# A change to a kernel

A Trainium2 kernel in raw Bass. Each change is traced through the code before it is run; then its result is given, and at the end why.

## The inputs

From the reference program:

~~~python
D_MODEL = 1024
BATCH = 1
SEQ = 256
DEPTH = 2
CTX_LEN = 256
GRID_W = 64
N_MIXERS = 4
Q_BLOCK = 128
ROPE_THETA = 10000.0
NORM_EPS = 1e-6
N_MOD = 9
D_FF = 2816
NEG_INF = -1e30
DA_QK_DIM = 64
DA_HEADS = D_MODEL // (2 * DA_QK_DIM)
DA_V_DIM = 2 * DA_QK_DIM
DA_QKV = 2 * DA_HEADS * 2 * DA_QK_DIM + DA_HEADS * DA_V_DIM
GA_HEAD_DIM = 128
GA_HEADS = D_MODEL // GA_HEAD_DIM
GA_KV_HEADS = 2
MLA_HEADS = 16
MLA_Q_RANK = 256
MLA_KV_RANK = 128
MLA_NOPE_DIM = 64
MLA_ROPE_DIM = 32
MLA_V_DIM = 64
SWA_HEAD_DIM = 64
SWA_HEADS = D_MODEL // SWA_HEAD_DIM
SWA_KV_HEADS = 2
WINDOW = 128
BAND = Q_BLOCK + 2 * WINDOW
DEPTH_2 = 1
HEAD_DIM = 64
DSA_GROUPS = ((128, 1), (512, 4), (2048, 16))
DSA_HEADS_PER_GROUP = 4
DSA_HEADS = DSA_HEADS_PER_GROUP * len(DSA_GROUPS)
MOBA_HEADS = 8
MOBA_BLOCK = 256
MOBA_TOPK = 3
MOBA_Q_CHUNK = 64
D_FF_2 = ((8 * D_MODEL // 3 + 127) // 128) * 128
DSA_WIDTH = DSA_HEADS * HEAD_DIM
MOBA_WIDTH = MOBA_HEADS * HEAD_DIM
EPS = 1e-6
NEG = -1e30
def setup_inputs(seed=0):
    out = dict(first_inputs(seed))
    for name, value in second_inputs(seed + 1).items():
        if name != "x":
            out[name + "_2"] = value
    return out
def setup_inputs(seed=0):
    import zlib
    import numpy as np
    out = dict(_drawn_inputs(seed))
    spreads = {}
    factors = {'da_subln': 4.321,
     'ga_q_norm': 8.0,
     'ga_k_norm': 8.0,
     'norm_ffn1_2': 8.0,
     'norm_mix_2': 8.0,
     'norm_ffn2_2': 23.447,
     'norm_final_2': 8.123}
    for name, (base, spread) in spreads.items():
        noise = np.random.default_rng([zlib.crc32(name.encode()), seed]).standard_normal(out[name].shape)
        drawn = base * np.exp(spread * noise) if base else spread * noise
        out[name] = __import__('jax').numpy.asarray(drawn.astype(out[name].dtype))
    for name, factor in factors.items():
        out[name] = (out[name] * factor).astype(out[name].dtype)
    return out
~~~

## The kernel

This version passes the check below. Parts that the changes do not touch are left out, as marked.

~~~python
import numpy as np
import concourse.bass as bass
import concourse.mybir as mybir
D = 1024
CH = D // 128
CTX, SEQ = 256, 256
TOK = CTX + SEQ
FULL, LAT = slice(0, TOK), slice(CTX, TOK)
DFF = 2816
FCH = DFF // 128
EPS = 1e-6
MASKED = -1e30
GRID_W = 64
THETA = 10000.0
RING = 6
AHEAD = 4
TW = 1024
DA_HEADS, DA_QK = 8, 64
GA_HEADS, GA_KV, GA_DIM = 8, 2, 128
DSA_GROUPS = ((128, 1), (512, 4), (2048, 16))
DSA_HPG = 4
MOBA_HEADS, HEAD64 = 8, 64
LAMBDA_INIT = 0.2
MODS = 9 * CH
ADA_SLOTS = 4
ADA_FIRST = 2 * CH
ADA_FREE = 4
ADA_OUT = (3, 3, 3, 3, 2, 2)
COL = {}
# ... lines 30 to 34 left out
NCOL = _at
TAB = {"ident": 0, "rot": 128, "da_cos": 256, "da_sin": 512, "ga_cos": 768, "ga_sin": 1024}
NTAB = 1280
DIST = {("dsa", 0): 0, ("dsa", 1): 384, ("moba", 0): 1152, ("moba", 1): 1280}
NDIST = 1536
def halves(tok):
    return [LAT, slice(0, CTX)] if tok == FULL else [LAT]
# ... lines 42 to 45 left out
    ada, at = {}, ADA_FIRST
# ... lines 47 to 53 left out
    out, t, f, norms, sums, gated, pieces = [], 0, 0, 0, 0, 0, 0
    for n, (kind, tok_in, tok_out, layer, part) in enumerate(spec):
# ... lines 56 to 77 left out
def out_pieces(kind, tok):
    if tok == LAT:
        return [(j, LAT, {"ffn": 4 + j % 2, "b2": j % 2, "ga": (0, 1, 4, 5)[j % 4]}[kind]) for j in range(CH)]
    first, banks = (6, (4, 5, 0, 1)) if kind == "ffn" else (2, (4, 5, 0, 1))
    tail = [(j, half) for half in halves(FULL) for j in range(first, CH)]
    return [(j, FULL, 4 + j % 2 if kind == "ffn" else j) for j in range(first)] \
        + [(j, half, banks[i % 4]) for i, (j, half) in enumerate(tail)]
def out_parts(kind):
    return [(0, 8), (8, 15), (15, 22)] if kind == "ffn" else [(0, 8)]
FILL_UNITS = 3
FILL_KEPT = {"da": 4, "ga": 2, "b2": 0}
def mixer_plan(kind, t0):
    sets, t, idx, U = [], t0, 0, 0
    def item(what, s, g, tok, **more):
        nonlocal t, idx
        it = {"what": what, "s": s, "g": g, "tok": tok, "t": t, "idx": idx, "norm": False, "rope": False, **more}
        t, idx = t + 1, idx + 1
        return it
# ... lines 96 to 104 left out
        for h in range(GA_HEADS):
            g = h // (GA_HEADS // GA_KV)
            items = []
            if h % (GA_HEADS // GA_KV) == 0:
                kv = [item("k", h, 0, FULL, norm=True, rope=True, par=g % 2), item("v", h, 0, FULL, par=g % 2)]
                items += kv
            items.append(item("q", h, 0, LAT, norm=True, rope=True, par=0, place=h % 3))
            sets.append({"s": h, "items": items, "q": items[-1:], "k": kv[:1], "v": kv[1:],
                         "units": [{"qt": qt, "keys": TOK, "ocol": qt * 128} for qt in (2, 3)]})
    else:
        for s in range(6):
            ng = 3 if s < 2 else 1
            items = [item(w, s, g, LAT, par=s % 2) for g in range(ng) for w in "qkv"]
            sets.append({"s": s, "items": items, "q": items[0::3], "k": items[1::3], "v": items[2::3],
                         "units": [{"qt": qt, "j": j, "keys": 128 * (qt + 1), "ocol": (2 * j + qt) * 128}
                                   for j in (0, 1) for qt in (1, 0)]})
    for st in sets:
        st["first_unit"] = U
        for u in st["units"]:
            u.update(U=U, set=st, tiles=u["keys"] // 128)
            U += 1
        st["last_unit"] = U - 1
    order, turns, ropes, norms, clock, pending = [], 0, 0, 0, 0, []
    heads = done = 0
    def add(op, x):
        nonlocal turns, ropes, norms, heads
        entry = [op, x, None]
        if op in ("ss", "rot", "vtr", "T", "oss"):
            entry[2] = turns
            turns += 1
        if op == "rot":
            ropes += 1
            x["rope_n"] = ropes
        if op == "ss":
            norms += 1
            x["norm_n"] = norms
        if op in ("ss", "vtr", "oss"):
            x["turn"] = entry[2]
        if op == "oss":
            heads += 1
        order.append(entry)
    def add_T(u):
        u["blocks"] = [(g, kt) for g in range(len(u["set"]["v"])) for kt in range(u["tiles"])]
        u["turns"] = []
        for a in range(0, len(u["blocks"]), 4):
            u["turns"].append(turns)
            add("T", (u, a, min(a + 4, len(u["blocks"]))))
        u["turn"] = turns - 1
    def add_part(part):
        nonlocal clock
        add("proj", part)
        clock += 1
        it, _, k1 = part
        if k1 == CH:
            if it["norm"] or it["rope"] or it["what"] == "v":
                pending.append(("ss" if it["norm"] else "rot" if it["rope"] else "vtr", it, clock + 2))
    def prepare(n):
        op, it, _ = pending.pop(n)
        add(op, it)
        if op == "ss":
            pending.append(("rot", it, clock + 2))
    def prepare_due():
        for n, (_, _, due) in enumerate(pending):
            if due <= clock:
                prepare(n)
                return
    def prepare_all(of):
        while True:
            n = next((n for n, (_, it, _) in enumerate(pending) if any(it is o for o in of)), None)
            if n is None:
                return
            prepare(n)
    def parts(s):
        if s >= len(sets):
            return []
        return [(it, k, k + 2) for it in sets[s]["items"] if it["idx"] not in begun for k in range(0, CH, 2)]
# ... lines 181 to 195 left out
    units = [u for st in sets for u in st["units"]]
# ... lines 197 to 199 left out
        last = sets[-1]["s"]
        filler = [(d, k, min(k + 2, last), min(k + 2, last)) for k in range(0, last, 2) for d in range(2)]
    kept = FILL_KEPT[kind]
    def fill(count):
        nonlocal clock
        while count and len(filler) > kept and filler[0][3] <= done:
            add("early", filler.pop(0)[:3])
            clock += 1
            count -= 1
    LAG = 2
    for U in range(len(units) + LAG):
# ... lines 211 to 216 left out
            nxt, n, nu = parts(st["s"] + ahead), U - st["first_unit"], len(st["units"])
            mine = nxt[n * len(nxt) // nu:(n + 1) * len(nxt) // nu]
        fills = 1 if not mine and U >= len(units) - FILL_UNITS else 0
        third = -(-len(mine) // 3)
        if old:
            add_T(old)
        if 1 <= U <= len(units):
            add("C", units[U - 1])
        for part in mine[:third]:
            add_part(part)
        fill(fills)
        prepare_due()
        if u:
            if U == st["first_unit"]:
                prepare_all(st["q"] + st["k"])
            add("S", u)
        for part in mine[third:2 * third]:
            add_part(part)
        fill(fills)
        prepare_due()
        if old:
            if old["U"] == old["set"]["first_unit"]:
                prepare_all(old["set"]["v"])
            add("PV", old)
            if old["U"] == old["set"]["last_unit"]:
                if old["set"]["s"]:
                    prepare_all(sets[old["set"]["s"] - 1:old["set"]["s"]])
                add("O", old["set"])
                if kind == "da":
                    pending.append(("oss", old["set"], clock + 2))
                else:
# ... lines 248 to 260 left out
def build(nc, A):
    F32, F32R = mybir.dt.float32, mybir.dt.float32r
    ACT, ALU, AX = mybir.ActivationFunctionType, mybir.AluOpType, mybir.AxisListType
    BLOCKS, COLS = sub_blocks()
    N_TILES = len(COLS)
    END = {"n": len(BLOCKS), "np": BLOCKS[-1]["np"] + 1, "layer": None}
    EXP_SET, SILU_SET, SIG_SET = "natural_log_exp_and_others", "silu_and_others", "sigmoid_and_others"
# ... lines 268 to 273 left out
    def region(start):
        at = [start]
        def take(name, shape, dt=F32):
            t = nc.alloc_sbuf_tensor_at(name, [128, *shape], dt, offset=at[0])
            at[0] += (int(np.prod(shape)) * 4 + 31) // 32 * 32
            return t
        return take, at
# ... lines 281 to 306 left out
    take, at = region(GU0)
    q_st, k_st = take("q_st", [2, 768]), take("k_st", [2, 768])
# ... lines 309 to 319 left out
    take, at = region(MIX0)
# ... lines 321 to 331 left out
    take, at = region(MISC0)
# ... lines 333 to 346 left out
    psum = nc.alloc_psum_tensor("psum", [128, 8, 512], F32)
    PVB, SUMS, RSTD = 2, 6, 7
    ITEM_BANKS = (2, 3, 4, 5)
    PAIR_BANKS = (2, 4, 0)
    TURN = (3, 7)
# ... lines 352 to 365 left out
    shift_sum, shift_ready = sem("shift_sum"), sem("shift_ready")
    lam_sum, lam_exp, lam_ready, lam_step = sem("lam_sum"), sem("lam_exp"), sem("lam_ready"), sem("lam_step")
    h_ready, hsq_ready, hacc_ready, hss_ready = sem("h_ready"), sem("hsq_ready"), sem("hacc_ready"), sem("hss_ready")
    lat_done = sem("lat_done")
    ln_done, rstd_h_ready, rstd_y_ready = sem("ln_done"), sem("rstd_h_ready"), sem("rstd_y_ready")
    v1_ready, uhi_ready, ulo_ready = sem("v1_ready"), sem("uhi_ready"), sem("ulo_ready")
    gate_scaled, up_scaled = sem("gate_scaled"), sem("up_scaled")
    silu_ready, g_ready, ghi_ready, gu_ready = sem("silu_ready"), sem("g_ready"), sem("ghi_ready"), sem("gu_ready")
    y_evac, ysq_ready, yacc_ready, yss_ready = sem("y_evac"), sem("ysq_ready"), sem("yacc_ready"), sem("yss_ready")
    sqsum_zero, ymul_ready = sem("sqsum_zero"), sem("ymul_ready")
    out_ready, out_done = sem("out_ready"), sem("out_done")
    MS = {}
    for kind in ("da", "ga", "b2"):
        MS[kind] = {name: sem(f"{kind}_{name}") for name in (
            "proj_evac", "turn_ready", "turn_free0", "turn_free1", "rs_ready", "normed", "qk_ready", "s_ready", "biased",
            "max_part", "max_ready", "exp_done", "recip", "comb_part", "pc_ready", "pv_ready", "osq_ready",
            "o_evac", "on_ready", "ohi_ready", "olo_ready")}
    sig_ready, gate_part, gate_sum, mhi_ready, merged_ready = (sem("sig_ready"), sem("gate_part"), sem("gate_sum"),
                                                               sem("mhi_ready"), sem("merged_ready"))
    PAIR0, ADA0 = 2, 2
    def conds(b):
        if b["layer"] is None:
            return [(b["tok"], None)]
        both = [(slice(0, CTX), 2 * b["layer"] + 1), (LAT, 2 * b["layer"])]
        return [x for x in both if b["tok"] in (FULL, x[0])]
    def width(tok):
        return tok.stop - tok.start
    def ada_tile(phase, slot):
        if phase == "output":
            return ada_out[:, slot, :]
        return (ada_hi if slot < 2 else ada_lo)[:, slot % 2, :]
    def first_tile(n):
        return first_a[:, n, :] if n < 7 else first_b[:, n - 7, :]
    def u_count(b, p, c):
        return 2 * c + p + 1 if b["n"] == 0 else CH * (b["up"] + p) + c + 1
    def other(tok):
        return slice(0, CTX) if tok == LAT else LAT
    def v_count(b, p, c):
        return 2 * c + p + 1 if b["n"] == 0 else CH * (b["vp"] + p) + c + 1
    def plain_gain(b, c):
        g = COL["norm2"] + b["part"] * CH + c
        return col[:, g:g + 1]
    def shift_of(b, m, c):
        n = MODS * b["layer"] + 3 * b["part"] * CH + c
        return mcol[:, m % 2, n:n + 1]
    def sq_of(c, tok):
        return sq[:, c % 2, tok]
    def tail_of(b, half):
        return [i for i, (_, tok, _) in enumerate(b["pieces"]) if tok == half]
    def bank_before(b, i):
        return max((k for k in range(i) if b["pieces"][k][2] == b["pieces"][i][2]), default=None)
    def piece_end(b, i):
        j, tok, _ = b["pieces"][i]
        if b["split"] and tok == LAT:
            splits = [x for x in BLOCKS if x["split"] and x["n"] < b["n"]]
            return lat_done, sum(len(tail_of(x, LAT)) for x in splits) + tail_of(b, LAT).index(i) + 1
        parts = len(out_parts(b["kind"]))
        return tile_used, b["t_out"] + parts * (j + 1)
    LATE = {"ffn": {"m": 0, "v3": 1}, "da": {"r1": 0, "r4": 1, "m": 2, "v0": 3, "v2": 4, "v4": 5}}
    def late_piece(b, point):
        n = LATE[b["kind"]].get(point) if b["split"] else None
        return None if n is None else tail_of(b, halves(FULL)[1])[n]
    HEADS_AT = {"r3": 0, "r6": 1, "m": 2, "v0": 3, "v4": 4, "v7": 5}
    def pair_bank(m):
        return PAIR_BANKS[m % 3]
    def item_bank(it, n_first):
        return ITEM_BANKS[it["idx"]] if it["idx"] < n_first else it["idx"] % 2
    plans = {b["kind"]: mixer_plan(b["kind"], b["t_body"]) for b in BLOCKS if b["kind"] != "ffn"}
    def item_stage(it):
        n = width(it["tok"])
        off = it.get("place", it["g"]) * SEQ
        if it["what"] == "v":
            return vT[:, off:off + n]
        return (q_st if it["what"] == "q" else k_st)[:, it["par"], off:off + n]
    def latents(it):
        n = width(it["tok"])
        off = it.get("place", it["g"]) * SEQ + n - SEQ
        return (q_st if it["what"] == "q" else k_st)[:, it["par"], off:off + SEQ]
    def v_tile(it, kt):
        off = it["g"] * SEQ + kt * 128
        return v_st[:, it["par"], off:off + 128]
    def scores_of(kind, u):
        b0 = 4 + 2 * (u["U"] % 2)
        if kind == "da":
            return psum[:, 4:6, 0:u["keys"]]
        n = u["keys"] * len(u["set"]["v"])
        return psum[:, b0:b0 + 2, :].rearrange("p a b -> p (a b)")[:, 0:n]
    def pv_bank(kind, s):
        return 5 if kind == "ga" and s % 2 else PVB
    def turn_freed(S, turn):
        return S[f"turn_free{turn % 2}"], turn // 2 + 1
    def slope_col(kind, u, g):
        s = u["set"]["s"]
        n = DSA_HPG * g + 2 * s + u["j"] if s < 2 else len(DSA_GROUPS) * DSA_HPG + 2 * (s - 2) + u["j"]
        c = COL["slopes"] + n
        return col[:, c:c + 1]
    def lag_of(kind):
        return 1 if kind == "da" else 2
    def exps_through(kind, U):
        return (2 if kind == "da" else 1) * (U + 1)
    block_cm = nc.Block()
    block = block_cm.__enter__()
    @block.sync
    def _(sp):
# ... lines 470 to 473 left out
        def load_ada(phase, n, slot):
            if n >= ADA_FIRST + ADA_SLOTS:
                sp.wait_ge(m_done, n - ADA_SLOTS + 1)
            sp.dma_start(ada_tile(phase, slot), A["ada_w"][n]).then_inc(ada_landed[slot], 16)
        def load(src, t):
            if t >= RING:
                sp.wait_ge(tile_used, t - RING + 1)
            sp.dma_start(w_raw[:, t % RING, 0:COLS[t]], src).then_inc(raw_landed[t % RING], 16)
        def load_whole(dram, t0, n0, n1):
            for n in range(n0, n1):
                load(dram[n], t0 + n)
# ... lines 485 to 537 left out
        def rest(t):
            slot, cols = t % RING, COLS[t]
            pool.wait_ge(hi_ready, t + 1)
            step = TW // 4 if any(0 <= t - b["t_body"] < RING for b in BLOCKS) else cols
            for a in range(0, cols, step):
                w = slice(a, a + step)
                last = pool.tensor_tensor(w_lo[:, slot, w], w_raw[:, slot, w], w_hi[:, slot, w].bitcast(F32), ALU.subtract)
            last.then_inc(lo_ready, 1)
        def rests(t, end):
            for n in range(t, end):
                rest(n)
        rests(0, N_TILES)
    @block.scalar
    def _(act):
        logs = [0]
        scalar = nc.scalar
        def head(t):
            slot, cols = t % RING, COLS[t]
            act.wait_ge(raw_landed[slot], 16 * (t // RING + 1))
            scalar.activation(w_hi[:, slot, 0:cols], w_raw[:, slot, 0:cols], ACT.Copy).then_inc(hi_ready, 1)
        def tile_done(t):
            act.wait_ge(tile_used, t + 1)
        made = [0]
        def heads_to(t):
            while made[0] <= min(t, N_TILES - 1):
                head(made[0])
                made[0] += 1
        def refill(t):
            heads_to(t + AHEAD)
        def rstd_of(out, ss, scale, ready, freed=None, log=None):
            log = out if log is None else log
            ln = scalar.activation(log, ss, ACT.Ln, bias=eps, scale=scale)
            if freed is not None:
                ln.then_inc(*freed[:1], 1)
                act.wait_ge(*freed)
            else:
                ln.then_inc(ln_done, 1)
                logs[0] += 1
                act.wait_ge(ln_done, logs[0])
            scalar.activation(out, log, ACT.Exp, scale=-0.5).then_inc(ready, 1)
# ... lines 578 to 584 left out
        def square(nb, p, tok, c):
            act.wait_ge(h_ready, CH * (nb["np"] + p) + c + 1)
            if c >= 2:
                act.wait_ge(hacc_ready, (CH - 1) * (nb["np"] + p) + max(c - 2, 1))
            scalar.activation(sq_of(c, tok), h[:, c, tok], ACT.Square).then_inc(hsq_ready, 1)
        def rstd_h(nb, p, tok):
            act.wait_ge(hss_ready, nb["np"] + p + 1)
            total, kept = psum[:, RSTD, tok], rstd[:, tok]
            out, log = (kept, total) if nb.get("raw") else (total, kept)
            rstd_of(out, psum[:, SUMS, tok], 1.0 / D, rstd_h_ready, log=log)
        def rstd_y(b, p, tok):
            act.wait_ge(yss_ready, b["gp"] + p + 1)
            rstd_of(psum[:, SUMS, tok], psum[:, SUMS, tok], 1.0 / D, rstd_y_ready, log=rstd[:, tok])
        def u_high(nb, p, tok, c):
            if nb["raw"]:
                act.wait_ge(h_ready, CH * (nb["np"] + p) + c + 1)
                scalar.activation(u_hi[:, c, tok], h[:, c, tok], ACT.Identity, scale=plain_gain(nb, c)).then_inc(uhi_ready, 1)
                return
            act.wait_ge(v1_ready, v_count(nb, p, c))
            if nb["layer"] is None:
                scalar.activation(u_hi[:, c, tok], v1[:, c % 4, tok], ACT.Copy).then_inc(uhi_ready, 1)
            else:
                (_, m), = conds({**nb, "tok": tok})
                scalar.activation(u_hi[:, c, tok], v1[:, c % 4, tok], ACT.Identity, bias=shift_of(nb, m, c))\
                      .then_inc(uhi_ready, 1)
# ... lines 610 to 629 left out
        def piece_square(b, i):
            _, tok, bank = b["pieces"][i]
            act.wait_ge(*piece_end(b, i))
            if b["pc"] + i >= 2:
                act.wait_ge(yacc_ready, b["pc"] + i - 1)
            scalar.activation(sq[:, i % 2, tok], psum[:, bank, tok], ACT.Square).then_inc(ysq_ready, 1)
        def transition(b, nb):
            t0 = nb["t_body"] if nb["n"] < len(BLOCKS) else N_TILES
            def at(point):
                i = late_piece(b, point)
                if i is not None:
                    piece_square(b, i)
                if b["split"] and point in HEADS_AT:
                    heads_to(t0 + HEADS_AT[point])
# ... lines 644 to 710 left out
        def mixer(b):
            kind = b["kind"]
            S = MS[kind]
# ... lines 714 to 731 left out
            for op, x, turn in order:
# ... lines 733 to 744 left out
                elif op == "S":
                    U = x["U"]
                    act.wait_ge(S["max_ready"], U + 1)
                    if U >= 2:
                        act.wait_ge(S["pc_ready"], U - 1)
# ... lines 750 to 783 left out
        def gates(b):
            scalar.preload_act_table_set(SIG_SET)
            t0 = b["t_body"] + 30
            for j in range(CH):
                for n, sig in ((0, sig_a), (1, sig_b)):
                    tile_done(t0 + 3 * j + n)
                    scalar.activation(sig[:, j % 2, :], psum[:, 4 * (j % 2) + n, 0:SEQ], ACT.Sigmoid).then_inc(sig_ready, 1)
                    refill(t0 + 3 * j + n)
                tile_done(t0 + 3 * j + 2)
                refill(t0 + 3 * j + 2)
            scalar.preload_act_table_set(EXP_SET)
# ... lines 795 to 805 left out
    def _(dve):
# ... lines 807 to 812 left out
        for c in range(1, CH):
# ... lines 814 to 817 left out
            vec.tensor_tensor(sq_first[:, c, :] if c == CH - 1 else total, sq_first[:, 0, :] if c == 1 else total,
                              sq_first[:, c, :], ALU.add).then_inc(first_sum, 1)
        dve.wait_ge(consts_in, 32)
        for m in range(2):
# ... lines 822 to 825 left out
        def dot(tile, c, q, junk, out, behind=1):
            dve.wait_ge(ada_dot, q - behind + ADA0)
            vec.tensor_tensor_reduce(out=psum[:, junk:junk + 2, :].rearrange("p a b -> p (a b)"), in0=tile,
                                     in1=silu_c[:, c, :], scale=1.0, scalar=0.0, op0=ALU.mult, op1=ALU.add,
                                     accum_out=out).then_inc(ada_dot, 1)
        FIRST_DOTS = 2 * CH
        def dots_before(n):
            return FIRST_DOTS + 2 * (n - ADA_FIRST)
        def ada(tile, n, junk):
            dve.wait_ge(m_done, n - 1)
            for c in range(2):
                if junk == SUMS:
                    dot(tile, c, dots_before(n) + c, junk, ada_sum[:, n % 2, c:c + 1], 0)
                else:
                    dot(tile, c, dots_before(n) + c, junk + 2 * c, ada_sum[:, n % 2, c:c + 1])
            dve.wait_ge(ada_dot, dots_before(n + 1) + ADA0)
            bias = COL["ada_b"] + n
            vec.tensor_scalar(mcol[:, :, n:n + 1], ada_sum[:, n % 2, :].rearrange("p (c o) -> p c o", o=1),
                              col[:, bias:bias + 1], None, ALU.add).then_inc(m_done, 1)
        def ada_tile_in(n, slot):
            dve.wait_ge(ada_landed[slot], 16 * (1 + (n - ADA_FIRST) // ADA_SLOTS))
        n_coefs = [0]
        def ada_finish(n0, n1):
            dve.wait_ge(m_done, n1)
            for layer in range(2):
                for part in range(3):
# ... lines 852 to 854 left out
                    for c in range(2):
                        n = 3 * (2 * layer + c) + part
                        if n0 < scale + CH <= n1:
                            vec.scalar_tensor_tensor(out=a_col[:, n, :], in0=mcol[:, c, scale:scale + CH], scalar=1.0,
                                                     in1=col[:, pre:pre + CH], op0=ALU.add, op1=ALU.mult).then_inc(coefs, 1)
                            n_coefs[0] += 1
                        if n0 < gate + CH <= n1:
# ... lines 862 to 867 left out
        def norm_gain(b, m, c):
            if m is None:
                return plain_gain(b, c)
            return a_col[:, 3 * m + b["part"], c:c + 1]
        def hacc(nb, p, tok, c):
            if c == 0:
                return
            done = (CH - 1) * (nb["np"] + p) + c - 1
            dve.wait_ge(hsq_ready, CH * (nb["np"] + p) + c + 1)
            if c > 1:
                dve.wait_ge(hacc_ready, done)
            total = psum[:, RSTD, tok]
            out = sq_of(c, tok) if c == CH - 1 else total
            vec.tensor_tensor(out, sq_of(0, tok) if c == 1 else total, sq_of(c, tok), ALU.add).then_inc(hacc_ready, 1)
        def v_part(nb, p, tok, c, r=None):
            (_, m), = conds({**nb, "tok": tok})
            vec.scalar_tensor_tensor(out=v1[:, c % 4, tok], in0=h[:, c, tok], scalar=norm_gain(nb, m, c),
                                     in1=psum[:, RSTD, tok] if r is None else r[:, tok],
                                     op0=ALU.mult, op1=ALU.mult).then_inc(v1_ready, 1)
        def u_low(nb, p, tok, c):
            (_, m), = conds({**nb, "tok": tok})
            dve.wait_ge(uhi_ready, u_count(nb, p, c))
            if nb["raw"]:
                last = vec.scalar_tensor_tensor(out=u_lo[:, c, tok], in0=h[:, c, tok], scalar=plain_gain(nb, c),
                                                in1=u_hi[:, c, tok].bitcast(F32), op0=ALU.mult, op1=ALU.subtract)
            elif nb["layer"] is None:
                last = vec.tensor_tensor(u_lo[:, c, tok], v1[:, c % 4, tok], u_hi[:, c, tok].bitcast(F32), ALU.subtract)
            else:
                last = vec.scalar_tensor_tensor(out=u_lo[:, c, tok], in0=v1[:, c % 4, tok], scalar=shift_of(nb, m, c),
                                                in1=u_hi[:, c, tok].bitcast(F32), op0=ALU.add, op1=ALU.subtract)
            last.then_inc(ulo_ready, 1)
        def residual_mul(b, p, tok, c):
            if c >= 2:
                dve.wait_ge(h_ready, CH * (b["rp"] + p) + c - 1)
            vec.tensor_tensor(psum[:, SUMS + c % 2, other(tok)], y[:, c, tok], psum[:, SUMS, tok], ALU.mult)\
               .then_inc(ymul_ready, 1)
        def residual_add(b, p, tok, c):
            dve.wait_ge(ymul_ready, CH * (b["gp"] + p) + c + 1)
            vec.tensor_tensor(h[:, c, tok], psum[:, SUMS + c % 2, other(tok)], h[:, c, tok], ALU.add).then_inc(h_ready, 1)
        def piece(b, i):
            j, tok, bank = b["pieces"][i]
            dve.wait_ge(*piece_end(b, i))
            dve.wait_ge(ysq_ready, b["pc"] + i + 1)
            if b["pc"] + i:
                dve.wait_ge(yacc_ready, b["pc"] + i)
            vec.tensor_tensor(sqsum[:, tok], sqsum[:, tok], sq[:, i % 2, tok], ALU.add).then_inc(yacc_ready, 1)
            for part, m in conds({**b, "tok": tok}):
                gate = g_col[:, 3 * m + b["part"], j:j + 1]
                last = vec.tensor_scalar(y[:, j, part], psum[:, bank, part], gate, None, ALU.mult)
            last.then_inc(y_evac, 1)
        def transition(b, nb):
            def at(point):
                i = late_piece(b, point)
                if i is not None:
                    piece(b, i)
# ... lines 923 to 953 left out
        def first_norm(b):
            one_more, g = stat[:, 0, :], COL["norm_g"]
            bias = COL["ada_b"] + CH
            vec.tensor_scalar(one_more, col[:, bias:bias + CH], 1.0, None, ALU.add).then_inc(scale_step, 1)
            dve.wait_ge(scale_step, 1)
            dve.wait_ge(silu_c_ready, 1)
# ... lines 960 to 979 left out
            dve.wait_ge(lam_step, 1)
            vec.tensor_scalar(neg_lam, small[:, 6:7], -LAMBDA_INIT, None, ALU.add).then_inc(lam_ready, 1)
        def ffn_body(b):
            tok, f = b["tok"], b["f"]
# ... lines 984 to 1013 left out
        def output(b):
            n, tok = b["n"], b["tok_out"]
            if b["layer"] is None:
                nb = BLOCKS[n + 1] if n + 1 < len(BLOCKS) else END
                weight = 1.0 if b["part"] == 1 else 0.5
                for i, (j, _, bank) in enumerate(b["pieces"]):
                    dve.wait_ge(*piece_end(b, i))
                    vec.scalar_tensor_tensor(out=h[:, j, tok], in0=psum[:, bank, tok], scalar=weight,
                                             in1=h[:, j, tok], op0=ALU.mult, op1=ALU.add).then_inc(h_ready, 1)
                    if j:
                        hacc(nb, 0, LAT, j - 1)
# ... lines 1025 to 1042 left out
        def mixer(b):
            kind = b["kind"]
            S = MS[kind]
# ... lines 1046 to 1051 left out
            def combine(u):
                U = u["U"]
                n = u["keys"] * (len(u["set"]["v"]) if kind == "b2" else 1)
                maps = 2 if kind == "da" else 1
                dve.wait_ge(S["exp_done"], exps_through(kind, U))
                vec.reciprocal(stat[:, U % 4, 6:6 + maps], stat[:, U % 4, 4:4 + maps]).then_inc(S["recip"], 1)
                dve.wait_ge(S["recip"], U + 1)
                if U >= 2:
                    dve.wait_ge(S["turn_ready"], t_turn[U - 2] + 1)
                out = pcomb[:, U % 2, 0:n]
                if kind != "da":
                    vec.tensor_scalar(out, prob[:, U % 2, 0:n], stat[:, U % 4, 6:7], None, ALU.mult).then_inc(S["pc_ready"], 1)
                    return
                vec.tensor_tensor(stat[:, U % 4, 7:8], stat[:, U % 4, 7:8], neg_lam, ALU.mult)
                vec.tensor_scalar(prob[:, U % 2, 0:n], prob[:, U % 2, 0:n], stat[:, U % 4, 6:7], None, ALU.mult)\
                   .then_inc(S["comb_part"], 1)
                dve.wait_ge(S["comb_part"], U + 1)
                vec.scalar_tensor_tensor(out=out, in0=prob[:, U % 2, 512:512 + n], scalar=stat[:, U % 4, 7:8],
                                         in1=prob[:, U % 2, 0:n], op0=ALU.mult, op1=ALU.add).then_inc(S["pc_ready"], 1)
            dve.wait_ge(tables_in, 16)
            if kind == "da":
# ... lines 1073 to 1075 left out
            for op, x, turn in order:
# ... lines 1077 to 1082 left out
                elif op == "rot":
# ... lines 1084 to 1088 left out
                    vec.tensor_tensor(rope_a[:, :], latents(x), cos, ALU.mult)
                    vec.tensor_tensor(rope_b[:, :], psum[:, TURN[turn % 2], 0:SEQ], sin, ALU.mult).then_inc(turn_freed(S, turn)[0], 1)
                    dve.wait_ge(*turn_freed(S, turn))
                    vec.tensor_tensor(latents(x), rope_a[:, :], rope_b[:, :], ALU.add).then_inc(S["qk_ready"], 1)
                elif op == "vtr":
                    dve.wait_ge(S["turn_ready"], turn + 1)
                    n = width(x["tok"])
                    vec.tensor_copy(v_st[:, x["par"], x["g"] * SEQ:x["g"] * SEQ + n], psum[:, TURN[turn % 2], 0:n])\
                       .then_inc(turn_freed(S, turn)[0], 1)
                elif op == "C":
                    combine(x)
                elif op == "S":
                    U = x["U"]
                    dve.wait_ge(S["s_ready"], U + 1)
                    maps = 2 if kind == "da" else 1
                    if kind == "b2":
                        if U >= 2:
                            dve.wait_ge(S["exp_done"], U - 1)
                        n, ng = x["keys"], len(x["set"]["v"])
                        d0 = DIST["dsa" if ng > 1 else "moba", x["qt"]]
                        for g in range(ng):
                            vec.scalar_tensor_tensor(out=sbias[:, U % 2, g * n:g * n + n], in0=dist[:, d0 + g * n:d0 + g * n + n],
                                                     scalar=slope_col(kind, x, g), in1=scores_of(kind, x)[:, g * n:g * n + n],
                                                     op0=ALU.mult, op1=ALU.add).then_inc(S["biased"], 1)
                        biased += ng
                        x["biased"] = biased
                        dve.wait_ge(S["biased"], biased)
                        src = sbias[:, U % 2, 0:ng * n]
                    else:
                        src = scores_of(kind, x)
                    vec.tensor_reduce(stat[:, U % 4, 0:maps], src, AX.X, ALU.max, negate=True).then_inc(S["max_part"], 1)
                    dve.wait_ge(S["max_part"], U + 1)
                    vec.tensor_scalar(stat[:, U % 4, 2:2 + maps], stat[:, U % 4, 0:maps], scale, None, ALU.mult)\
                       .then_inc(S["max_ready"], 1)
                elif op == "T":
                    u, _, _ = x
                    t_turn[u["U"]] = u["turn"]
                elif op == "O":
                    dve.wait_ge(S["pv_ready"], x["last_unit"] + 1)
                    s = x["s"]
                    if kind == "da":
                        dve.wait_ge(S["osq_ready"], s + 1)
                        if s:
                            dve.wait_ge(S["olo_ready"], s)
# ... lines 1133 to 1153 left out
        def gates(b):
            t0 = b["t_body"] + 30
            for j in range(CH):
# ... lines 1157 to 1162 left out
                dve.wait_ge(gate_part, j + 1)
                vec.tensor_tensor(mg[:, j % 2, :], sig_a[:, j % 2, :], sig_b[:, j % 2, :], ALU.add).then_inc(gate_sum, 1)
                dve.wait_ge(gate_sum, j + 1)
                vec.tensor_copy(mg_hi[:, j, :], mg[:, j % 2, :]).then_inc(mhi_ready, 1)
# ... lines 1167 to 1184 left out
    def _(pe):
        mm = nc.tensor.matmul
        pe.wait_ge(set_up, 2)
        def blocks(slot, out, moving, ks, first=0, start=True, stop=True, ready=None, rest_ready=None):
            for n, k in enumerate(ks):
                if ready is not None:
                    ready(k)
                w = slice((first + n) * 128, (first + n + 1) * 128)
                x_hi, x_lo = moving(k)
                mm(out, w_hi[:, slot, w], x_hi, start=start and n == 0, stop=False)
                mm(out, w_lo[:, slot, w], x_hi, start=False, stop=False)
                if rest_ready is not None:
                    rest_ready(k)
                last = mm(out, w_hi[:, slot, w], x_lo, start=False, stop=stop and n == len(ks) - 1)
            return last
        def split(t):
            pe.wait_ge(lo_ready, t + 1)
            return t % RING
        def y_sum(b, p):
            tok = halves(b["tok_out"])[p]
            pe.wait_ge(yacc_ready, b["pc"] + tail_of(b, tok)[-1] + 1)
            if last_norm(b, p):
                pe.wait_ge(rstd_h_ready, last_norm(b, p))
            mm(psum[:, SUMS, tok], ones[:, :], sqsum[:, tok], start=True, stop=True).then_inc(yss_ready, 1)
        def last_norm(b, p):
            return BLOCKS[b["n"] + 1]["np"] + p
        def h_sum(nb, p, tok=None):
            tok = tok or halves(FULL)[p]
            pe.wait_ge(hacc_ready, (CH - 1) * (nb["np"] + p + 1))
            mm(psum[:, SUMS, tok], ones[:, :], sq_of(CH - 1, tok), start=True, stop=True).then_inc(hss_ready, 1)
        def normed(tok):
            return lambda k: (u_hi[:, k, tok], u_lo[:, k, tok])
        def keep_clock(bank):
            for _ in range(8):
                mm(psum[:, bank, 0:128], ones[:, :], ones[:, :], start=True, stop=True)
        def u_chunk(b, p):
            return {"ready": lambda k: pe.wait_ge(uhi_ready, u_count(b, p, k)),
                    "rest_ready": lambda k: pe.wait_ge(ulo_ready, u_count(b, p, k))}
        def first_phase(b, tiles, extra=()):
# ... lines 1224 to 1227 left out
            def run(p, t, bank, ks):
                if p == 0 and t not in waited:
                    waited.add(t)
                    pe.wait_ge(lo_ready, t + 1)
                half = parts[p]
                return blocks(t % RING, psum[:, bank, half], normed(half), ks, first=ks[0], start=ks[0] == 0,
                              stop=ks[-1] == CH - 1, **u_chunk(b, p))
            def ends(n, p):
                if p == len(parts) - 1:
                    full = [i for i, (_, _, tok) in enumerate(tiles) if tok == b["tok"]]
                    return len(tiles) - n if n == full[-1] else 1
                return 0
            def done(last, count):
                if count:
                    last.then_inc(tile_used, count)
# ... lines 1243 to 1281 left out
        def start_phase(b, tiles):
            pe.wait_ge(silu_t_ready, 1)
            pe.wait_ge(first_sum, CH - 1)
            mm(psum[:, SUMS, :], ones[:, :], sq_first[:, CH - 1, :], start=True, stop=True).then_inc(first_sum, 1)
            def shift(c):
                pe.wait_ge(shift_in[c], 16)
                if c == 0:
                    pe.wait_ge(first_rstd, 1)
                if c >= 2:
                    pe.wait_ge(shift_ready, c - 1)
                for k in range(CH):
                    last = mm(psum[:, SUMS + c % 2, 0:2], first_tile(CH + c)[:, k * 128:(k + 1) * 128], silu_t[:, k, :],
                              start=k == 0, stop=k == CH - 1)
                last.then_inc(shift_sum, 1)
            def run(t, bank, tok, k):
                if k == 0:
                    pe.wait_ge(lo_ready, t + 1)
                last = blocks(t % RING, psum[:, bank, tok], normed(tok), [k], first=k, start=k == 0, stop=k == CH - 1,
                              **u_chunk(b, 1))
                if k == CH - 1:
                    last.then_inc(tile_used, 1)
# ... lines 1303 to 1363 left out
                            if i in late and hook[0] == late.index(i) and k0 < hook[1] < k1:
                                blocks(slot, psum[:, bank, tok], moving(tok), range(at, hook[1]), first=at - k0,
                                       start=at == 0, stop=False)
                                at = hook[1]
                                run()
                        last = blocks(slot, psum[:, bank, tok], moving(tok), range(at, k1), first=at - k0,
                                      start=at == 0, stop=ends, ready=None if i else ready)
                    if not (b["split"] and tok == LAT):
                        last.then_inc(tile_used, 1)
                    elif ends:
                        last.then_inc(lat_done, 1)
        def mixer(b):
            kind = b["kind"]
            S = MS[kind]
            order, n_items, n_first = plans[kind]
            biased = 0
            pe.wait_ge(tables_in, 16)
            freed = {}
            def item_ready(it):
                if it["rope"]:
                    pe.wait_ge(S["qk_ready"], it["rope_n"])
                else:
                    pe.wait_ge(S["proj_evac"], it["idx"] + 1)
            def turn_wait(turn):
                if turn == 0:
                    pe.wait_ge(S["proj_evac"], 2)
                if turn >= 2:
                    pe.wait_ge(*turn_freed(S, turn - 2))
            for op, x, turn in order:
                if op == "first":
                    first_phase(b, [(it["t"], item_bank(it, n_first), it["tok"]) for it in x])
# ... lines 1395 to 1408 left out
                elif op == "rot":
# ... lines 1410 to 1413 left out
                    turn_wait(turn)
                    mm(psum[:, TURN[turn % 2], 0:SEQ], rot, latents(x), start=True, stop=True).then_inc(S["turn_ready"], 1)
                elif op == "vtr":
                    pe.wait_ge(S["proj_evac"], x["idx"] + 1)
                    turn_wait(turn)
                    src = item_stage(x)
                    for kt in range(width(x["tok"]) // 128):
                        last = nc.tensor.transpose(psum[:, TURN[turn % 2], kt * 128:(kt + 1) * 128],
                                                   src[:, kt * 128:(kt + 1) * 128], ident)
                    last.then_inc(S["turn_ready"], 1)
                elif op == "S":
                    U, st, n = x["U"], x["set"], x["keys"]
                    if U == 0:
                        pe.wait_ge(S["proj_evac"], n_first)
                    for it in st["q"] + st["k"]:
                        if U == st["first_unit"]:
                            item_ready(it)
                    if kind == "b2":
                        if U >= 2:
                            pe.wait_ge(S["biased"], freed[U - 2])
                        biased += len(st["v"])
                        freed[U] = biased
                    elif U >= lag_of(kind):
                        pe.wait_ge(S["exp_done"], exps_through(kind, U - lag_of(kind)))
                    out = scores_of(kind, x)
                    if kind == "ga":
                        q = latents(st["q"][0])[:, x["qt"] * 128 - CTX:x["qt"] * 128 - CTX + 128]
                        last = mm(out, q, k_st[:, st["k"][0]["par"], 0:n], start=True, stop=True)
                    elif kind == "da":
                        for m in range(2):
                            rows = slice(64 * m, 64 * m + 64)
                            q = q_st[rows, st["q"][0]["par"], x["qt"] * 128:x["qt"] * 128 + 128]
                            last = mm(out[:, m, :], q, k_st[rows, st["k"][0]["par"], 0:n], start=True, stop=True)
                    else:
                        rows = slice(64 * x["j"], 64 * x["j"] + 64)
                        for g in range(len(st["v"])):
                            q0 = g * SEQ + x["qt"] * 128
                            last = mm(out[:, g * n:g * n + n], q_st[rows, st["q"][g]["par"], q0:q0 + 128],
                                      k_st[rows, st["k"][g]["par"], g * SEQ:g * SEQ + n], start=True, stop=True)
                    last.then_inc(S["s_ready"], 1)
                elif op == "T":
                    u, a, e = x
                    pe.wait_ge(S["pc_ready"], u["U"] + 1)
                    turn_wait(turn)
                    for n in range(a, e):
                        last = nc.tensor.transpose(psum[:, TURN[turn % 2], (n - a) * 128:(n - a + 1) * 128],
                                                   pcomb[:, u["U"] % 2, n * 128:(n + 1) * 128], ident)
                    last.then_inc(S["turn_ready"], 1)
                elif op == "PV":
                    st, U = x["set"], x["U"]
                    done = x["turns"] + [it["turn"] for it in st["v"]]
                    for bank in range(2):
                        if any(n % 2 == bank for n in done):
                            pe.wait_ge(*turn_freed(S, max(n for n in done if n % 2 == bank)))
                    if U == st["first_unit"] and st["s"]:
# ... lines 1469 to 1471 left out
                        elif kind == "da":
                            pe.wait_ge(S["o_evac"], st["s"])
                            pe.wait_ge(S["osq_ready"], st["s"])
                        else:
                            pe.wait_ge(S["olo_ready"], st["s"])
                    for n, (g, kt) in enumerate(x["blocks"]):
                        last = mm(psum[:, pv_bank(kind, st["s"]), x["ocol"]:x["ocol"] + 128], v_tile(st["v"][g], kt),
                                  probT[:, U % 2, n * 128:(n + 1) * 128], start=n == 0, stop=n == len(x["blocks"]) - 1)
                    last.then_inc(S["pv_ready"], 1)
                elif op == "early":
                    d, k0, k1 = x
# ... lines 1483 to 1496 left out
                elif op == "oss":
                    pe.wait_ge(S["osq_ready"], x["s"] + 1)
                    turn_wait(turn)
                    mm(psum[:, TURN[turn % 2], :], ones[:, :], o_sq[:, :], start=True, stop=True).then_inc(S["turn_ready"], 1)
        def gates(b):
            t0 = b["t_body"] + 30
            branch = lambda k: (y_hi[:, k, :], y_lo[:, k, :])
            def chunk(j, early=False):
                bank = 4 * (j % 2)
                if not early:
                    pe.wait_ge(merged_ready, j + 1)
                    for n in range(2):
                        t = t0 + 3 * j + n
                        blocks(split(t), psum[:, bank + n, 0:SEQ], normed(LAT), range(CH)).then_inc(tile_used, 1)
                slot = split(t0 + 3 * j + 2)
                if early:
                    pe.wait_ge(MS["b2"]["olo_ready"], 6)
                blocks(slot, psum[:, bank + 2, 0:SEQ], branch, range(0, 2))
                blocks(slot, psum[:, bank + 3, 0:SEQ], branch, range(2, 6), first=2).then_inc(tile_used, 1)
            for j in range(CH):
                chunk(j, early=j == 0)
# ... lines 1518 to 1534 left out
def _tiles(w):
    k, m = w.shape
    return np.ascontiguousarray(w.reshape(k // 128, 128, m // 128, 128).transpose(2, 1, 0, 3).reshape(m // 128, 128, k))
def _columns(v):
    return v.reshape(-1, CH, 128).transpose(2, 0, 1).reshape(128, -1)
def _tables():
# ... lines 1541 to 1546 left out
    def rope(dim):
        n = dim // 4
        pos = np.arange(SEQ)
        freqs = (f32(THETA) ** (-np.arange(n, dtype=f32) / f32(n))).astype(f32)
        ang = np.concatenate([(pos // GRID_W).astype(f32)[:, None] * freqs, (pos % GRID_W).astype(f32)[:, None] * freqs], 1)
        ang = np.repeat(ang, 2, axis=1)
        ang = np.tile(ang, (1, 128 // dim)).T
        return [np.cos(ang).astype(f32), np.sin(ang).astype(f32)]
# ... lines 1555 to 1557 left out
    def table(ok):
        return np.where(ok, -delta, f32(MASKED) * 1e3).astype(f32)
# ... lines 1560 to 1562 left out
    for qt in range(2):
        parts += [d[qt * 128:qt * 128 + 128, 0:128 * (qt + 1)] for d in dsa]
    for qt in range(2):
        parts.append(moba[qt * 128:qt * 128 + 128, 0:128 * (qt + 1)])
    dist = np.concatenate(parts, axis=1)
    def slopes(n):
        return (f32(2.0) ** (f32(-8.0) * np.arange(1, n + 1, dtype=f32) / f32(n))).astype(f32)
    sl = np.concatenate([slopes(len(DSA_GROUPS) * DSA_HPG), slopes(MOBA_HEADS)])
    return np.ascontiguousarray(tables), np.ascontiguousarray(dist), np.broadcast_to(sl, (128, 20))
def kernel(**inputs):
    import concourse.bacc as bacc
    from concourse.bass_utils import run_bass_kernel_spmd
    I = {k: np.asarray(v) for k, v in inputs.items()}
# ... lines 1576 to 1582 left out
    X = {"columns": col, "tables": tables, "dist": dist}
# ... lines 1584 to 1597 left out
    per = GA_HEADS // GA_KV
# ... lines 1599 to 1608 left out
    for name, a in X.items():
        arrays[f"in_{name}"] = np.ascontiguousarray(a)
        A[name] = nc.dram_tensor(f"in_{name}", list(a.shape), mybir.dt.float32, kind="ExternalInput").ap()
    A["out"] = nc.dram_tensor("out", [128, CH, SEQ], mybir.dt.float32, kind="ExternalOutput").ap()
# ... lines 1613 to 1617 left out
~~~

## The check

Each version is built for the chip and then run in the instruction-level simulator with its race detector on. The run must end, and the outputs must be finite and agree with the reference within bounds. A version can fail by a data race, a semaphore race, a deadlock, NaN or inf, wrong values, a read of memory that it has not written, or a refusal by the build. The simulator fills memory that was never written with NaN and refuses most reads of bytes that still belong to an earlier tile.

## Change 1, to the kernel above

~~~diff
--- before.py
+++ after.py
@@ -117,7 +117,7 @@
             items = [item(w, s, g, LAT, par=s % 2) for g in range(ng) for w in "qkv"]
             sets.append({"s": s, "items": items, "q": items[0::3], "k": items[1::3], "v": items[2::3],
                          "units": [{"qt": qt, "j": j, "keys": 128 * (qt + 1), "ocol": (2 * j + qt) * 128}
-                                   for j in (0, 1) for qt in (1, 0)]})
+                                   for qt in (1, 0) for j in (0, 1)]})
     for st in sets:
         st["first_unit"] = U
         for u in st["units"]:
@@ -229,7 +229,11 @@
         if u:
             if U == st["first_unit"]:
                 prepare_all(st["q"] + st["k"])
-            add("S", u)
+            if kind != "b2":
+                add("S", u)
+            elif U % 2 == 0:
+                add("S", u)
+                add("S", units[U + 1])
         for part in mine[third:2 * third]:
             add_part(part)
         fill(fills)
@@ -378,7 +382,7 @@
     for kind in ("da", "ga", "b2"):
         MS[kind] = {name: sem(f"{kind}_{name}") for name in (
             "proj_evac", "turn_ready", "turn_free0", "turn_free1", "rs_ready", "normed", "qk_ready", "s_ready", "biased",
-            "max_part", "max_ready", "exp_done", "recip", "comb_part", "pc_ready", "pv_ready", "osq_ready",
+            "max_part", "max_ready", "shared_bank", "exp_done", "recip", "comb_part", "pc_ready", "pv_ready", "osq_ready",
             "o_evac", "on_ready", "ohi_ready", "olo_ready")}
     sig_ready, gate_part, gate_sum, mhi_ready, merged_ready = (sem("sig_ready"), sem("gate_part"), sem("gate_sum"),
                                                                sem("mhi_ready"), sem("merged_ready"))
@@ -449,7 +453,12 @@
         if kind == "da":
             return psum[:, 4:6, 0:u["keys"]]
         n = u["keys"] * len(u["set"]["v"])
-        return psum[:, b0:b0 + 2, :].rearrange("p a b -> p (a b)")[:, 0:n]
+        return psum[:, b0, 0:n]
+    def score_part(u, g):
+        n = u["keys"]
+        if n * (g + 1) > TOK:
+            return psum[:, 6, u["j"] * n:u["j"] * n + n]
+        return psum[:, 4 + u["j"], g * n:g * n + n]
     def pv_bank(kind, s):
         return 5 if kind == "ga" and s % 2 else PVB
     def turn_freed(S, turn):
@@ -1108,7 +1117,7 @@
                         d0 = DIST["dsa" if ng > 1 else "moba", x["qt"]]
                         for g in range(ng):
                             vec.scalar_tensor_tensor(out=sbias[:, U % 2, g * n:g * n + n], in0=dist[:, d0 + g * n:d0 + g * n + n],
-                                                     scalar=slope_col(kind, x, g), in1=scores_of(kind, x)[:, g * n:g * n + n],
+                                                     scalar=slope_col(kind, x, g), in1=score_part(x, g),
                                                      op0=ALU.mult, op1=ALU.add).then_inc(S["biased"], 1)
                         biased += ng
                         x["biased"] = biased
@@ -1376,7 +1385,7 @@
             kind = b["kind"]
             S = MS[kind]
             order, n_items, n_first = plans[kind]
-            biased = 0
+            biased = shared = 0
             pe.wait_ge(tables_in, 16)
             freed = {}
             def item_ready(it):
@@ -1429,13 +1438,15 @@
                         if U == st["first_unit"]:
                             item_ready(it)
                     if kind == "b2":
-                        if U >= 2:
-                            pe.wait_ge(S["biased"], freed[U - 2])
                         biased += len(st["v"])
                         freed[U] = biased
+                        if U % 2:
+                            continue
+                        if U >= 2:
+                            pe.wait_ge(S["biased"], freed[U - 1])
                     elif U >= lag_of(kind):
                         pe.wait_ge(S["exp_done"], exps_through(kind, U - lag_of(kind)))
-                    out = scores_of(kind, x)
+                    out = scores_of(kind, x) if kind != "b2" else None
                     if kind == "ga":
                         q = latents(st["q"][0])[:, x["qt"] * 128 - CTX:x["qt"] * 128 - CTX + 128]
                         last = mm(out, q, k_st[:, st["k"][0]["par"], 0:n], start=True, stop=True)
@@ -1445,11 +1456,18 @@
                             q = q_st[rows, st["q"][0]["par"], x["qt"] * 128:x["qt"] * 128 + 128]
                             last = mm(out[:, m, :], q, k_st[rows, st["k"][0]["par"], 0:n], start=True, stop=True)
                     else:
-                        rows = slice(64 * x["j"], 64 * x["j"] + 64)
                         for g in range(len(st["v"])):
-                            q0 = g * SEQ + x["qt"] * 128
-                            last = mm(out[:, g * n:g * n + n], q_st[rows, st["q"][g]["par"], q0:q0 + 128],
-                                      k_st[rows, st["k"][g]["par"], g * SEQ:g * SEQ + n], start=True, stop=True)
+                            for pair in st["units"][U - st["first_unit"]:][:2]:
+                                rows = slice(64 * pair["j"], 64 * pair["j"] + 64)
+                                q0 = g * SEQ + x["qt"] * 128
+                                if pair["j"] and n * (g + 1) > TOK:
+                                    shared += 1
+                                    last.then_inc(S["shared_bank"], 1)
+                                    pe.wait_ge(S["shared_bank"], shared)
+                                last = mm(score_part(pair, g), q_st[rows, st["q"][g]["par"], q0:q0 + 128],
+                                          k_st[rows, st["k"][g]["par"], g * SEQ:g * SEQ + n], start=True, stop=True)
+                        last.then_inc(S["s_ready"], 2)
+                        continue
                     last.then_inc(S["s_ready"], 1)
                 elif op == "T":
                     u, a, e = x
~~~

### Trace

1. The diff, in order.
 - `mixer_plan`: the b2 unit order becomes (qt1,j0), (qt1,j1), (qt0,j0), (qt0,j1).
 - `mixer_plan`: at even U two "S" entries are added, for U and U+1. At odd U none is added.
 - Semaphores: `shared_bank` is added for each of the three kinds.
 - `scores_of` outside da returns `psum[:, b0, 0:n]`. The new `score_part(u, g)` picks bank 4+j, or bank 6.
 - DVE: `in1` of the bias step becomes `score_part(x, g)`.
 - PE: new counter `shared`, a wait on `freed[U - 1]` at even U, `continue` at odd U, pair matmuls, a wait on `shared_bank`, and `s_ready` +2.

2. Order of units. There are six sets of four units, so `first_unit` is 4s, always even, and `len(units)` is 24. U runs to 25, but `if u:` guards the block, so the last pair is `units[22]` and `units[23]`. Both members of a pair have one set and one qt. `ocol` is still (2j+qt)*128, so each head and query tile keeps its PV columns. The turns are read from the same plan by every engine.

3. Addresses of the scores. TOK is 512.
 - For qt1, n=256. g=0 takes columns 0:256 and g=1 takes 256:512 of bank 4+j. For g=2, 768 > 512, so the part goes to bank 6, columns 0:256 for j0 and 256:512 for j1.
 - For qt0, n=128. Three parts end at 384, all in bank 4+j.
 - With one group everything is in bank 4+j.
 - No part crosses a bank or overlaps another. PE and DVE call the same function, so they agree.

4. Could bank 7 or bank 3 now be hit by scores while turns use them? `TURN = (3, 7)`, and score parts use only 4, 5 and 6. PV uses bank 2, and later projection items use `idx % 2`, banks 0 and 1. The b2 output pieces use banks 0 and 1 too. The unit-0 write meets the first items' banks 2 to 5, but `pe.wait_ge(S["proj_evac"], n_first)` precedes it.

5. Bank 6 is SUMS, and the first pair writes it at U=0, where it used to be written first at U=1. The earlier users are the norm sum and its Ln on ScalarE. Both S entries came after the same U=0 `proj_evac` wait on the PE queue, and no later wait in the printed code separated old U=1 from that norm. The evacuation is partly left out, so its exact chain cannot be read here; nothing printed shows a use of bank 6 after it.

6. Do the two row tiles collide in bank 6? j0 uses rows 0:64 and j1 rows 64:128. The Trainium skill's PSUM page states that two TensorE writes from different row tiles of one tiling mode into one bank and quadrant raise a collision. In the g loop the order is bank 4, bank 5, bank 4, bank 5, bank 6, bank 6. Before the second bank 6 write, `last` is the j0 matmul of g=2. It gets `then_inc(S["shared_bank"], 1)` and PE waits for `shared`. That is an increment on the producing matmul, hence a completion. Sets 0 and 1 have one such pair each, giving values 1 and 2, each with one producer. Banks 4 and 5 each see a single row tile among the scores. This closes.

7. Accumulation bits: each score part is one matmul with `start=True, stop=True`. The second start in bank 6 clears bits but not the j0 data, and nothing accumulates onto it later.

8. `s_ready`: the last matmul of a pair adds 2. After pair 0 it is 2, after pair 2 it is 4, at the end 24. DVE waits U+1: for U=0 it needs 1 and for U=1 it needs 2, both met by the first increment. Does the last matmul's completion cover the other row tile? The TensorE page says matmuls complete in program order even across tiles. An increment larger than one is already used with `last.then_inc(tile_used, count)`.

9. Reuse of the score banks. At U=0, `freed[0]`=3. At odd U=1, `freed[1]`=6 is set before `continue`. At U=2 PE waits `biased` ≥ 6, after all six DVE reads of banks 4, 5 and 6. At U=4 it waits `freed[3]`=12. In set 2, U=8, `freed[7]`=24; at U=22, the count is 24+14=38, and `freed[21]` is 38. So single buffering is fully guarded.

10. Can that stronger wait deadlock? At U=2, PE needs DVE's S(0) and S(1). S(0) has no `exp_done` wait (U < 2), nor has S(1). At U=4, PE needs S(2) and S(3). DVE's S(3) waits `exp_done` ≥ 2, the exp of unit 1, whose ACT entry stands in iteration 0. On ACT, S(3) waits `pc_ready` ≥ 2, that is C(1), which DVE meets at iteration 2 ahead of S(2). C(1) waits `exp_done` ≥ 2, again from iteration 0. In general S(U+1) needs C(U-1), placed earlier in iteration U. The last pair, 22 and 23, needs C(21) in iteration 22. No cycle appears.

11. Two-slot buffers under pairing. `sbias` slot (U+1)%2 was last read by exp U-1; DVE's S(U+1) waits `exp_done` ≥ U, which covers it. `prob` of that slot was last read by combine U-1, covered by ACT's `pc_ready` ≥ U. `stat` slot (U+1)%4 last served U-3, already combined. `pcomb` is written at C, whose place and `t_turn[U - 2]` wait are unchanged.

12. Slot 1 now holds 768 columns where it held 384. Does it fit? The slot index is a dimension of one tensor, and slot 0 already took 768-wide slices, so the row is at least that wide. `prob` also takes 512:1024 in da.

13. Operand stages. `item_ready` still runs at the first unit, before the odd-U `continue`. The j1 reads moved ahead within their set only, and the set's items were projected before its first unit. Overwriting by set s+2 is guarded in lines left out; `s_ready` reaching last_unit+1 still follows the reads it counts.

14. `scores_of` for ga: n=512, one v item, so `psum[:, b0, 0:512]` is the old view. DVE and PE do not call it for b2. The ACT "S" body is partly left out, so whether it forms that view for b2 cannot be seen; b2's exp input by design is `sbias`. DVE's new `in1` is one PSUM tensor with SBUF `dist`, which is legal. The printed semaphores, grown by three, stay under the 256 on the core, of which some are reserved.

15. Weighing: no printed line gives a race, cycle or bad address. The riskiest new access is the j1 write into bank 6 behind the j0 write from another row tile; `pe.wait_ge(S["shared_bank"], shared)` closes it. Reuse by the next pair is closed by `freed[U - 1]`. What remains is the unseen ACT and evacuation code. The forecast is a pass.

Verdict before the run: it passes the check (chance of passing: 86 in 100).

### Result

The version passed the check. It also gave the right result on a Trainium2 chip.

## Why change 1 passed

A near version failed with a data race:

~~~text
PsumBankConflict: PSUM bank conflict (core 0): PE WRITE(psum) and the earlier PE WRITE(psum) both use PSUM bank 5, partitions 0-31, and nothing orders them: the earlier instruction is PE instruction #10984 and engine PE is only synchronized with PE instructions through #10962. PSUM collision: two Tensor Engine matmuls from different row tiles (stationary operands at SBUF partitions 64 and 0, tiling mode 64x128) write the same PSUM bank quadrant (partitions 0-127 and 0-127) without ordering. The PE array runs different row tiles of one tiling mode concurrently; on trn2 this is NRT error 1004 (PSUM_COLLISION) at 4 or more fp32 columns per matmul and silently wrong sums at 1-2 columns.
[cut]
~~~

From that version to this one (the hunks that bear on the fault; one other is left out):

~~~diff
--- before.py
+++ after.py
@@ -383,5 +383,5 @@
         MS[kind] = {name: sem(f"{kind}_{name}") for name in (
             "proj_evac", "turn_ready", "turn_free0", "turn_free1", "rs_ready", "normed", "qk_ready", "s_ready", "biased",
-            "max_part", "max_ready", "exp_done", "recip", "comb_part", "pc_ready", "pv_ready", "osq_ready",
+            "max_part", "max_ready", "shared_bank", "exp_done", "recip", "comb_part", "pc_ready", "pv_ready", "osq_ready",
             "o_evac", "on_ready", "ohi_ready", "olo_ready")}
     sig_ready, gate_part, gate_sum, mhi_ready, merged_ready = (sem("sig_ready"), sem("gate_part"), sem("gate_sum"),
@@ -454,8 +454,10 @@
             return psum[:, 4:6, 0:u["keys"]]
         n = u["keys"] * len(u["set"]["v"])
-        if kind == "b2":
-            n0 = u["U"] % 2 * n
-            return psum[:, 4:7, :].rearrange("p a b -> p (a b)")[:, n0:n0 + n]
         return psum[:, b0, 0:n]
+    def score_part(u, g):
+        n = u["keys"]
+        if n * (g + 1) > TOK:
+            return psum[:, 6, u["j"] * n:u["j"] * n + n]
+        return psum[:, 4 + u["j"], g * n:g * n + n]
     def pv_bank(kind, s):
         return 5 if kind == "ga" and s % 2 else PVB
@@ -1116,5 +1118,5 @@
                         for g in range(ng):
                             vec.scalar_tensor_tensor(out=sbias[:, U % 2, g * n:g * n + n], in0=dist[:, d0 + g * n:d0 + g * n + n],
-                                                     scalar=slope_col(kind, x, g), in1=scores_of(kind, x)[:, g * n:g * n + n],
+                                                     scalar=slope_col(kind, x, g), in1=score_part(x, g),
                                                      op0=ALU.mult, op1=ALU.add).then_inc(S["biased"], 1)
                         biased += ng
@@ -1384,5 +1386,5 @@
             S = MS[kind]
             order, n_items, n_first = plans[kind]
-            biased = 0
+            biased = shared = 0
             pe.wait_ge(tables_in, 16)
             freed = {}
@@ -1459,5 +1461,9 @@
                                 rows = slice(64 * pair["j"], 64 * pair["j"] + 64)
                                 q0 = g * SEQ + x["qt"] * 128
-                                last = mm(scores_of(kind, pair)[:, g * n:g * n + n], q_st[rows, st["q"][g]["par"], q0:q0 + 128],
+                                if pair["j"] and n * (g + 1) > TOK:
+                                    shared += 1
+                                    last.then_inc(S["shared_bank"], 1)
+                                    pe.wait_ge(S["shared_bank"], shared)
+                                last = mm(score_part(pair, g), q_st[rows, st["q"][g]["par"], q0:q0 + 128],
                                           k_st[rows, st["k"][g]["par"], g * SEQ:g * SEQ + n], start=True, stop=True)
                         last.then_inc(S["s_ready"], 2)
~~~

The place most exposed was a bank written by both heads. Their q and k slices start at partitions 0 and 64, so they are different row tiles. A skill page (PSUM) gives the rule: two TensorE writes from different row tiles of one tiling mode must not overlap in one bank and quadrant. Issue order does not prevent it.

`return psum[:, 4 + u["j"], g * n:g * n + n]` keeps head 0 in bank 4 and head 1 in bank 5. Only g=2 at n=256 leaves them, for bank 6. There the j0 matmul increments `shared_bank`, and `pe.wait_ge(S["shared_bank"], shared)` holds j1 until it completes.

The near version used `n0 = u["U"] % 2 * n` over flat banks 4 to 6. With three groups and 256 keys n is 768. Then j1, g=0 takes columns 768:1024 and j0, g=2 takes 512:768, both in bank 5, with no wait between. The message names bank 5 and stationary partitions 64 and 0. That is likely this pair, j1 being issued first. The same layout also put both heads in bank 4 for one group at n=256 (0:256 and 256:512).

Reuse by the next pair is held by `pe.wait_ge(S["biased"], freed[U - 1])`. Removing that wait was not run.

The trace in hindsight. The forecast was right. Step 6 decided it: write order 4, 5, 4, 5, 6, 6, and a completion wait between the last two. Steps 8 to 11 close the count, bank reuse, cycle and two-slot risks, and their numbers recount: `freed[21]` is 24+14=38, and `s_ready` ends at 24. 

Steps 5, 13 and 14 rested partly on left-out evacuation and ScalarE lines. The semaphore total in step 14 was not counted. The pass settles, for this build and these inputs, the doubts about the earlier first write to bank 6, stage overwriting and the unseen `scores_of` use. The separate chip run gave the right result.

To carry over. When heads on partitions 0:64 and 64:128 have their score matmuls interleaved, list the bank of every write in issue order. Two row tiles of one tiling mode may share a bank and quadrant only with a completion wait or an explicit drain between their writes, even at disjoint columns.
